# Second set of transpose-turn buffers for the pool layer's closing phase, with the SP, ACT and DVE code that selects between the sets

A Trainium2 kernel in raw Bass, reviewed for correctness before it was run.

## The reference

~~~python
import jax, jax.numpy as jnp
from jax import lax
import numpy as np
D_MODEL = 2048
BATCH = 1
SEQ = 256
DEPTH = 2
PLE_DIM = 256
N_MIXERS = 2
RET_HEADS = 8
RET_QK_DIM = D_MODEL // RET_HEADS
RET_V_DIM = 2 * D_MODEL // RET_HEADS
RET_PROJ = 2 * RET_HEADS * RET_QK_DIM + 2 * RET_HEADS * RET_V_DIM
RET_CHUNK = 128
ROPE_BASE = 10000.0
POOL_WIDTH = 2 * D_MODEL
POOL_WINDOWS = (2, 4, 8, 16)
POOL_GROUPS = len(POOL_WINDOWS)
POOL_GROUP_DIM = POOL_WIDTH // POOL_GROUPS
N_RET_LAYERS = (DEPTH + 1) // 2
N_POOL_LAYERS = DEPTH // 2
NORM_EPS = 1e-6
GN_EPS = 1e-5
kernel_name = "retnet_pool_interleaved_hybrid"
def rms_norm(x, gain):
    x32 = x.astype(jnp.float32)
    y = x32 * lax.rsqrt(jnp.mean(x32 * x32, axis=-1, keepdims=True) + NORM_EPS)
    return (y * gain.astype(jnp.float32)).astype(x.dtype)
def rotate_pairs(x, cos, sin):
    xr = x.reshape(x.shape[:-1] + (x.shape[-1] // 2, 2))
    x0, x1 = xr[..., 0], xr[..., 1]
    out = jnp.stack([x0 * cos - x1 * sin, x1 * cos + x0 * sin], axis=-1)
    return out.reshape(x.shape)
def retention_branch(xn, w_in, w_out):
    b, s, _ = xn.shape
    h, dk, dv, c = RET_HEADS, RET_QK_DIM, RET_V_DIM, RET_CHUNK
    n = s // c
    f32 = jnp.float32
    q, k, v, g = jnp.split(xn @ w_in, [h * dk, 2 * h * dk, 2 * h * dk + h * dv], axis=-1)
    q = q.reshape(b, s, h, dk).astype(f32)
    k = k.reshape(b, s, h, dk).astype(f32)
    v = v.reshape(b, s, h, dv).astype(f32)
    pos = jnp.arange(s, dtype=f32)
    freq = ROPE_BASE ** (-jnp.linspace(0.0, 1.0, dk // 2, dtype=f32))
    ang = pos[:, None] * freq[None, :]
    cos = jnp.cos(ang)[None, :, None, :]
    sin = jnp.sin(ang)[None, :, None, :]
    q = rotate_pairs(q, cos, sin)
    k = rotate_pairs(k, cos, sin) * (dk ** -0.5)
    log_gamma = jnp.log1p(-(2.0 ** (-5.0 - jnp.arange(h, dtype=f32))))
    idx = jnp.arange(c, dtype=f32)
    diff = idx[:, None] - idx[None, :]
    inner_decay = jnp.where(diff[None] >= 0,
                            jnp.exp(jnp.maximum(diff, 0.0)[None] * log_gamma[:, None, None]),
                            0.0)
    q_decay = jnp.exp((idx + 1.0)[:, None] * log_gamma[None, :])
    k_decay = jnp.exp((c - 1.0 - idx)[:, None] * log_gamma[None, :])
    chunk_decay = jnp.exp(c * log_gamma)
    qc = q.reshape(b, n, c, h, dk)
    kc = k.reshape(b, n, c, h, dk)
    vc = v.reshape(b, n, c, h, dv)
    scores = jnp.einsum('bnihd,bnjhd->bnhij', qc, kc) * inner_decay
    y_inner = jnp.einsum('bnhij,bnjhv->bnihv', scores, vc)
    def step(state, inp):
        q_n, k_n, v_n = inp
        y = jnp.einsum('bihd,bhdv->bihv', q_n, state) * q_decay[None, :, :, None]
        state = state * chunk_decay[None, :, None, None] + jnp.einsum(
            'bjhd,bjhv->bhdv', k_n * k_decay[None, :, :, None], v_n)
        return state, y
    state0 = jnp.zeros((b, h, dk, dv), f32)
    _, y_cross = lax.scan(step, state0, (jnp.moveaxis(qc, 1, 0), jnp.moveaxis(kc, 1, 0),
                                         jnp.moveaxis(vc, 1, 0)))
    y = (y_inner + jnp.moveaxis(y_cross, 0, 1)).reshape(b, s, h, dv)
    mu = jnp.mean(y, axis=-1, keepdims=True)
    var = jnp.mean(jnp.square(y - mu), axis=-1, keepdims=True)
    y = ((y - mu) * lax.rsqrt(var + GN_EPS)).reshape(b, s, h * dv).astype(xn.dtype)
    return (jax.nn.silu(g) * y) @ w_out
def pool_branch(xn, w_in, w_group, scale, w_out):
    b, s, _ = xn.shape
    u, g = jnp.split(xn @ w_in, 2, axis=-1)
    u32 = u.astype(jnp.float32)
    csum = jnp.cumsum(u32, axis=1)
    t = jnp.arange(s)
    outs = []
    for gi, w in enumerate(POOL_WINDOWS):
        lo, hi = gi * POOL_GROUP_DIM, (gi + 1) * POOL_GROUP_DIM
        c_g = csum[..., lo:hi]
        c_lag = jnp.pad(c_g, ((0, 0), (w, 0), (0, 0)))[:, :s]
        cnt = jnp.minimum(t + 1, w).astype(jnp.float32)[None, :, None]
        outs.append((c_g - c_lag) / cnt - u32[..., lo:hi])
    d = jnp.stack(outs, axis=2).astype(xn.dtype)
    mixed = jnp.einsum('bsgc,gce->bsge', d, w_group).reshape(b, s, POOL_WIDTH) * scale
    return (mixed * jax.nn.silu(g)) @ w_out
def setup_inputs(seed: int = 0) -> dict:
    key = jax.random.key(seed)
    ks = jax.random.split(key, 16)
    nrm = jax.random.normal
    f32 = jnp.float32
    x = nrm(ks[0], (BATCH, SEQ, D_MODEL), f32)
    p = nrm(ks[1], (DEPTH, BATCH, SEQ, PLE_DIM), f32)
    ret_norm = 1.0 + 0.02 * nrm(ks[2], (N_RET_LAYERS, D_MODEL), f32)
    ret_w_in = nrm(ks[3], (N_RET_LAYERS, D_MODEL, RET_PROJ), f32) * D_MODEL ** -0.5
    ret_w_out = nrm(ks[4], (N_RET_LAYERS, RET_HEADS * RET_V_DIM, D_MODEL), f32) * (RET_HEADS * RET_V_DIM) ** -0.5
    pool_norm = 1.0 + 0.02 * nrm(ks[5], (N_POOL_LAYERS, D_MODEL), f32)
    pool_w_in = nrm(ks[6], (N_POOL_LAYERS, D_MODEL, 2 * POOL_WIDTH), f32) * D_MODEL ** -0.5
    pool_w_group = nrm(ks[7], (N_POOL_LAYERS, POOL_GROUPS, POOL_GROUP_DIM, POOL_GROUP_DIM), f32) * POOL_GROUP_DIM ** -0.5
    pool_scale = 1.0 + 0.1 * nrm(ks[8], (N_POOL_LAYERS, POOL_WIDTH), f32)
    pool_w_out = nrm(ks[9], (N_POOL_LAYERS, POOL_WIDTH, D_MODEL), f32) * POOL_WIDTH ** -0.5
    ple_norm = 1.0 + 0.02 * nrm(ks[10], (DEPTH, D_MODEL), f32)
    ple_w_gate = nrm(ks[11], (DEPTH, D_MODEL, D_MODEL), f32) * D_MODEL ** -0.5
    ple_w_proj = nrm(ks[12], (DEPTH, PLE_DIM, D_MODEL), f32) * PLE_DIM ** -0.5
    final_norm = 1.0 + 0.02 * nrm(ks[13], (D_MODEL,), f32)
    return {"x": x, "p": p, "ret_norm": ret_norm, "ret_w_in": ret_w_in, "ret_w_out": ret_w_out,
            "pool_norm": pool_norm, "pool_w_in": pool_w_in, "pool_w_group": pool_w_group,
            "pool_scale": pool_scale, "pool_w_out": pool_w_out, "ple_norm": ple_norm,
            "ple_w_gate": ple_w_gate, "ple_w_proj": ple_w_proj, "final_norm": final_norm}
def reference(x, p, ret_norm, ret_w_in, ret_w_out, pool_norm, pool_w_in, pool_w_group,
              pool_scale, pool_w_out, ple_norm, ple_w_gate, ple_w_proj, final_norm):
    h = x
    for i in range(DEPTH):
        j = i // N_MIXERS
        if i % N_MIXERS == 0:
            h = h + retention_branch(rms_norm(h, ret_norm[j]), ret_w_in[j], ret_w_out[j])
        else:
            h = h + pool_branch(rms_norm(h, pool_norm[j]), pool_w_in[j], pool_w_group[j],
                                pool_scale[j], pool_w_out[j])
        gate = jax.nn.sigmoid(rms_norm(h, ple_norm[i]) @ ple_w_gate[i])
        h = h + gate * (p[i] @ ple_w_proj[i])
    return rms_norm(h, final_norm)
_drawn_inputs = setup_inputs
def setup_inputs(seed=0):
    import zlib
    import numpy as np
    out = dict(_drawn_inputs(seed))
    spreads = {}
    factors = {'ret_norm': 2.847, 'pool_norm': 5.36, 'ple_norm': 50.847, 'final_norm': 7.686}
    for name, (base, spread) in spreads.items():
        noise = np.random.default_rng([zlib.crc32(name.encode()), seed]).standard_normal(out[name].shape)
        drawn = base * np.exp(spread * noise) if base else spread * noise
        out[name] = __import__('jax').numpy.asarray(drawn.astype(out[name].dtype))
    for name, factor in factors.items():
        out[name] = (out[name] * factor).astype(out[name].dtype)
    return out
~~~

## The kernel before

This version failed with a data race:

~~~text
RaceCondition: Single-core race (core 0)
WRITE(halves_p_82) without proper synchronization with prior op READ(halves_p_82) that updates halvesT_landed to 1008, but this WRITE only waited on halvesT_landed >= 992. The prior op is SDMA packets on HWDGE queue of SP (qSPDynamicHW) engines 0,1,2,3,4,5,6,7,8,9,10,11,12,13,14,15 (#332 on engine 0).
Prior Instruction I-684 :  SP DmaTransposeAnt out=[dt.uint16@halvesT_p_83_set:[[2048, 128], [256, 8], [1, 128]]] in=[dt.uint16@halves_p_82_set:[[2048, 128], [1, 1024]]] tile_src_rows=16 tile_src_cols=128  update:S[halvesT_landed]+=16
Current Instruction I-5637 : ACT TensorCopy wait:S[h_ready]>=10 out=[dt.uint16@halves_p_82_set:[[2048, 128], [1, 1024]]] in=[dt.uint16@h_set+1024:[[8192, 128], [1, 2], [2, 512]]]  update:S[halves_ready]++1
~~~

Parts that the change does not touch are left out, as marked.

~~~python
from contextlib import ExitStack
import concourse.bass as bass
from concourse import mybir
F32 = mybir.dt.float32
F32R = mybir.dt.float32r
I32 = mybir.dt.int32
U16 = mybir.dt.uint16
ALU = mybir.AluOpType
ACT = mybir.ActivationFunctionType
AX = mybir.AxisListType
P = 128
D = 2048
TT = 2
SEQ = TT * P
COL = 512
NC = D // COL
KD = D // P
HEADS = 8
DK = D // HEADS
WINDOWS = (2, 4, 8, 16)
GROUPS = len(WINDOWS)
GDIM = 2 * D // GROUPS
KG = GDIM // P
KP = 2
NORM_EPS = 1e-6
GN_EPS = 1e-5
UNIT = 2
PIECE = 4
RING = 4
RAW = 4
KD_U = KD // UNIT
RO_U = COL // P // UNIT
PO_U = KG // UNIT
HEAD_U = 3 * KD_U + NC * RO_U
GROUP_U = 4 * KD_U + 2 * PO_U + NC * PO_U
EMB_U = NC
GATE_U = NC * KD_U
RET0 = 0
RET1 = 3 * KD_U
CLOSE_A = RET1 + (HEADS - 1) * HEAD_U
POOL0 = CLOSE_A + EMB_U + NC * RO_U + GATE_U
POOL1 = POOL0 + 4 * KD_U + 2 * PO_U
CLOSE_B = POOL1 + (GROUPS - 1) * GROUP_U
UNITS = CLOSE_B + EMB_U + NC * PO_U + GATE_U
PIECES = UNITS * UNIT // PIECE
STAGES = 5
MAGIC = 0x5F3759DF
NEWTON = 3
LAST = ((0, 0, COL, "C"), (1, 0, COL, "C"))
RS_STEPS = 3 + 3 * NEWTON
HEAD_STEPS = 3 + RS_STEPS
O_RET = (HEADS - 2) * NC
WARM = 18
PAD = WINDOWS[-1] // 2
WINDOW_STEPS = 5
U_FIRST = (KD_U + 3, 2 * KD_U + 3)
U_LATER = (2 * KD_U - 2, 3 * KD_U - 2)
LANDING = 7
TURNS = 2 * (HEADS - 1)
Z0 = EMB_U + NC * RO_U
Z1 = EMB_U + NC * PO_U
H_TURNS = (tuple((2, c, Z0 + KD_U * (c + 1) + 6, Z0 + KD_U * (c + 1) + (13 if c < 2 else 11)) for c in range(NC - 1)),
           tuple((3, c, EMB_U + PO_U * (c + 1) + 3, join) for c, join in enumerate((Z1 - 3, Z1 + 1, Z1 + 4))))
BY_PE = [(1, c) for c in range(NC)] + [(2, c) for c in range(NC - 1, NC)] + [(3, c) for c in range(NC - 1, NC)]
POOL_TURNS = TURNS + len(H_TURNS[0])
CLOSE_TURNS = POOL_TURNS + 4 * GROUPS - 2
LATE = 3
LAST_X = 6
FIRST = [(p, k) for k in range(4) for p in "AC"] + [("A", k) for k in range(4, KD_U)] + [("C", k) for k in range(4, KD_U)]
FIRST_X = {FIRST.index(("A", k)): k for k in range(1, KD_U)}
# ... lines 71 to 76 left out
    def wait(self):
        self.eng.wait_ge(self.sem, self.base + self.n)
def trunk(nc, stream, first0, first1, x, xT, pT, gains, pool_scale, final_gain, rope, decay, wider, counts, ident, out):
    with ExitStack() as ctx:
        def sb(name, shape, dt):
            return ctx.enter_context(nc.sbuf_tensor(name, shape, dt))
        def sem(name):
            return ctx.enter_context(nc.semaphore(name))
        idn = sb("idn", [P, P], F32)
        gain = sb("gain", [P, STAGES - 1, KD], F32)
        pscale = sb("pscale", [P, GROUPS * KG], F32)
        ssq = sb("ssq", [P, STAGES, TT, NC], F32)
        rs = sb("rs", [P, STAGES, TT], F32)
        stats = sb("stats", [P, TT, 6], F32)
        mv = sb("mv", [P, TT, 2], F32)
        rstd = sb("rstd", [P, TT], F32)
        nx2 = sb("nx2", [P, TT], F32)
        nt2 = sb("nt2", [P, TT], F32)
        ni2 = sb("ni2", [P, TT], I32)
        junk = sb("junk", [P, TT, COL], mybir.dt.bfloat16)
        warm = sb("warm", [P, 1], F32)
        ssq_end = [ssq[:, STAGES - 1, t, NC - 1:NC] for t in range(TT)]
        LINE = 512
        sb("line_pad", [P, (-nc.sbuf_base % LINE) // 32 * 8], F32)
        w_raw = sb("w_raw", [P, RAW, PIECE * COL], F32)
        w_hi = sb("w_hi", [P, RING, UNIT * COL], F32R)
        w_lo = sb("w_lo", [P, RING, UNIT * COL], F32R)
        xa_hi = sb("xa_hi", [P, KD, SEQ], F32R)
        xa_lo = sb("xa_lo", [P, KD, SEQ], F32R)
        oT0 = nc.sbuf_base
        oT_hi = sb("oT_hi", [P, KG, SEQ], F32R)
        oT_lo = sb("oT_lo", [P, KG, SEQ], F32R)
        h = sb("h", [P, TT, D], F32)
        emb0 = nc.sbuf_base
        emb = sb("emb", [P, TT, D], F32)
        def turn_buffers(name, a, b, c):
            return (nc.alloc_sbuf_tensor_at("halves" + name, [P, TT, 2, COL], U16, offset=a),
                    nc.alloc_sbuf_tensor_at("halvesT" + name, [P, 2 * COL // P, SEQ], U16, offset=b),
                    nc.alloc_sbuf_tensor_at("words" + name, [P, COL // P, SEQ], F32, offset=c))
        in_emb = turn_buffers("_e", emb0, emb0 + 4096, emb0 + 8192)
        words = in_emb[2]
        pT_hi = sb("pT_hi", [P, 2, KP, SEQ], F32R)
        pT_lo = sb("pT_lo", [P, 2, KP, SEQ], F32R)
        sig0 = nc.sbuf_base
        sig = sb("sig", [P, TT, COL], F32)
        p_raw = sig[:].rearrange("p t (k n) -> p t k n", n=SEQ)
        ARENA_KB = 48
        arena0 = nc.sbuf_base
        assert arena0 % LINE == 0
        sb("arena", [P, ARENA_KB * 256], F32)
        def at(name, kb, shape, dt):
            return nc.alloc_sbuf_tensor_at(name, shape, dt, offset=arena0 + kb * 1024)
        ropec = at("ropec", 0, [P, TT, DK], F32)
        ropes = at("ropes", 4, [P, TT, DK], F32)
        dec = at("dec", 8, [P, HEADS, SEQ], F32)
        qk = at("qk", 16, [P, TT, COL], F32)
        qk2 = at("qk2", 20, [P, TT, COL], F32)
        pr = at("pr", 20, [P, SEQ + P], F32)
        pr_hi = at("pr_hi", 22, [P, SEQ + P], F32R)
        qkT_hi = at("qkT_hi", 24, [P, 4, SEQ], F32R)
        qkT_lo = at("qkT_lo", 28, [P, 4, SEQ], F32R)
        v_hi = at("v_hi", 32, [P, TT, COL], F32R)
        v_lo = at("v_lo", 36, [P, TT, COL], F32R)
        xT_raw = at("xT_raw", 24, [P, KD * SEQ], F32)
        first = nc.alloc_sbuf_tensor_at("first", [P, KD + UNIT * (SEQ + COL)], F32, offset=emb0 + 8192)
        gain0 = first[:, 0:KD]
        x_first = [first[:, KD + b * (SEQ + COL):KD + b * (SEQ + COL) + SEQ] for b in range(UNIT)]
        w_first = [first[:, KD + b * (SEQ + COL) + SEQ:KD + (b + 1) * (SEQ + COL)] for b in range(UNIT)]
        def x_cols(k0, k1):
            return slice(k0 * SEQ, k1 * SEQ)
        yn = at("yn", 40, [P, TT, COL], F32)
        pr_lo = at("pr_lo", 44, [P, SEQ + P], F32R)
        xb_hi = at("xb_hi", 0, [P, KD, SEQ], F32R)
        xb_lo = at("xb_lo", 16, [P, KD, SEQ], F32R)
        u = at("u", 0, [P, TT, COL], F32)
        uT = at("uT", 4, [P, 4, SEQ], F32)
        dT_hi = at("dT_hi", 8, [P, KG, SEQ], F32R)
        dT_lo = at("dT_lo", 16, [P, KG, SEQ], F32R)
        gm = at("gm", 24, [P, 2, TT, COL], F32)
        sums = [nc.alloc_sbuf_tensor_at(f"sums{i}", [P, 4, PAD + SEQ], F32,
                                        offset=arena0 + 32 * 1024 + i * 4 * (PAD + SEQ) * 4) for i in range(2)]
        d_tmp = sums[0][:, :, PAD:]
        wide = at("wide", 43, [P, GROUPS * (GROUPS - 1)], F32)
        inv = at("inv", 44, [P, GROUPS, SEQ], F32)
        fgain = at("fgain", 32, [P, D], F32)
        half_oT = KG // 2 * SEQ * 4
        in_close = (turn_buffers("_r", oT0 + half_oT, oT0 + KG * SEQ * 4 + half_oT, arena0 + 32 * 1024),
                    turn_buffers("_p", arena0 + 40 * 1024, arena0 + 44 * 1024, sig0))
        acc = {n: [ctx.enter_context(nc.psum_tensor(f"acc{n}{t}", [P, COL], F32)) for t in range(TT)] for n in "ABC"}
        side = [ctx.enter_context(nc.psum_tensor(f"side{b}", [P, COL], F32)) for b in range(2)]
        w_landed = [sem(f"w_landed{s}") for s in range(RAW)]
        first_landed = [sem(f"first_landed{b}") for b in range(UNIT)]
        xT_landed = [sem(f"xT_landed{c}") for c in range(NC)]
        first_hi = sem("first_hi")
        first_lo = sem("first_lo")
        x0_hi = sem("x0_hi")
        x0_ready = sem("x0_ready")
        zero_ready = sem("zero_ready")
        gain_landed = sem("gain_landed")
        x_landed = [sem(f"x_landed{c}") for c in range(NC)]
        p_landed = sem("p_landed")
        rope_landed = sem("rope_landed")
        dec_landed = sem("dec_landed")
        idn_landed = sem("idn_landed")
        pscale_landed = sem("pscale_landed")
        inv_landed = sem("inv_landed")
        fgain_landed = sem("fgain_landed")
        stored = sem("stored")
        hi_ready = sem("hi_ready")
        lo_ready = sem("lo_ready")
        unit_used = sem("unit_used")
        p_hi = sem("p_hi")
        p_split = sem("p_split")
        hT_done = sem("hT_done")
        hT_hi = sem("hT_hi")
        xT_ready = sem("xT_ready")
        ssq_ready = sem("ssq_ready")
        rs_ready = sem("rs_ready")
        qk_read = sem("qk_read")
        qk_ready = sem("qk_ready")
        qkT_done = sem("qkT_done")
        qkT_hi_ready = sem("qkT_hi_ready")
        qkT_ready = sem("qkT_ready")
        st_done = sem("st_done")
        halves_ready = sem("halves_ready")
        halvesT_landed = sem("halvesT_landed")
        words_ready = sem("words_ready")
        turn_begun = sem("turn_begun")
        pr_whole = sem("pr_whole")
# ... lines 206 to 242 left out
        def _(sp):
# ... lines 244 to 252 left out
                sp.dma_start(xT_raw[:, cols], xT[:, cols]).then_inc(xT_landed[c], 16)
            rounds = stream.rearrange("(i s) p n -> i s p n", s=RAW)
            def next_round(i, s):
                sp.wait_ge(lo_ready, i * (2 * RAW) + (2 * s + 2 - 2 * RAW))
                sp.dma_start(w_raw[:, s, :], rounds[i, s, :, :]).then_inc(w_landed[s], 16)
            piece(1)
            xT_part(1)
            x_chunk(0)
            piece(2)
            x_chunk(1)
            piece(3)
            xT_part(2)
            x_chunk(2)
            next_round(1, 0)
            x_chunk(3)
            xT_part(3)
            next_round(1, 1)
            sp.dma_start(ropec[:], rope[0]).then_inc(rope_landed, 16)
            sp.dma_start(ropes[:], rope[1]).then_inc(rope_landed, 16)
            next_round(1, 2)
            next_round(1, 3)
            def transpose_halves(bufs):
                for t in range(TT):
                    sp.dma_start_transpose(bufs[1][:, :, t * P:(t + 1) * P],
                                           bufs[0][:, t, :, :].rearrange("p two n -> p (two n)")).then_inc(halvesT_landed, 16)
            def pieces(u0, u1, loop, n, turns, bufs):
                for q in range(u0 // 2, u1 // 2):
                    for j, u in enumerate(turns):
                        if u == 2 * q - u0:
                            sp.wait_ge(halves_ready, n + (2 * j + 2))
                            sp.sem_inc(turn_begun, 1)
                            transpose_halves(bufs[j])
                    next_round(loop + q // RAW, q % RAW)
            pieces(2 * 2 * RAW, RET1, 0, 0, (), ())
            with sp.Fori(1, HEADS) as hd:
                pieces(RET1, RET1 + HEAD_U, (hd - 1) * (HEAD_U // (2 * RAW)), hd * 4 - 4, (12, 20), [in_emb] * 2)
            pieces(CLOSE_A, POOL0, 0, 2 * TURNS, [H_TURNS[0][c][2] + 8 for c in range(2)], [in_close[0]] * 2)
            pieces(POOL0, POOL1, 0, 2 * TURNS + 4, (H_TURNS[0][2][2] + 8 - (POOL0 - CLOSE_A), 20, 28), [in_close[0], in_emb, in_emb])
            with sp.Fori(1, GROUPS) as g:
                pieces(POOL1, POOL1 + GROUP_U, (g - 1) * (GROUP_U // (2 * RAW)), g * 8 + (2 * POOL_TURNS - 4), (10, 16, 22, 30),
                       [in_emb] * 4)
            pieces(CLOSE_B, UNITS, 0, 2 * CLOSE_TURNS, [at_u + 9 for _stage, _c, at_u, _join in H_TURNS[1]], [in_close[1]] * 3)
            sp.wait_ge(out_v, 2)
            sp.wait_ge(out_a, 2)
            sp.dma_start(out[0:P, :], emb[:, 0, :]).then_inc(stored, 16)
            sp.wait_ge(out_v, 3)
            sp.wait_ge(out_a, 3)
            sp.dma_start(out[P:, 0:2 * COL], emb[:, 1, 0:2 * COL]).then_inc(stored, 16)
            sp.wait_ge(out_v, 4)
            sp.dma_start(out[P:, 3 * COL:], emb[:, 1, 3 * COL:]).then_inc(stored, 16)
            sp.wait_ge(stored, 4 * 16)
        @block.gpsimd
        def _(pool):
            pool.wait_ge(xT_landed[NC - 1], 16)
            pool.dma_start(idn[:], ident).then_inc(idn_landed, 16)
            pool.dma_start(gain[:], gains).then_inc(gain_landed, 16)
            pool.dma_start(pscale[:], pool_scale).then_inc(pscale_landed, 16)
            pool.wait_ge(rope_landed, 32)
            pool.dma_start(dec[:], decay).then_inc(dec_landed, 16)
            pool.dma_start(p_raw, pT).then_inc(p_landed, 16)
            pool.wait_ge(yT_done, 1)
            pool.dma_start(wide[:], wider).then_inc(inv_landed, 16)
            pool.dma_start(inv[:], counts).then_inc(inv_landed, 16)
            pool.wait_ge(d_ready, 2 * GROUPS)
            pool.dma_start(fgain[:], final_gain).then_inc(fgain_landed, 16)
        @block.tensor
        def _(pe):
            def products(t, s, pair, hi, lo, k0, first, last, a=0, n=COL):
                for b in range(UNIT):
                    xh = hi[:, k0 + b, t * P:(t + 1) * P]
                    xl = lo[:, k0 + b, t * P:(t + 1) * P]
                    wh = w_hi[:, s, b * COL + a:b * COL + a + n]
                    wl = w_lo[:, s, b * COL + a:b * COL + a + n]
                    pe.matmul(acc[pair][t][:, 0:n], xh, wh, start=first and b == 0, stop=False)
                    pe.matmul(acc[pair][t][:, 0:n], xh, wl, start=False, stop=False)
                    mm = pe.matmul(acc[pair][t][:, 0:n], xl, wh, start=False, stop=last and b == UNIT - 1)
                return mm
            def unit(u, base, pair, hi, lo, k0, first, last, seg=0):
                pe.wait_ge(lo_ready, base + (u + 1))
                for t in range(TT):
                    mm = products(t, (seg + u) % RING, pair, hi, lo, k0, first, last)
                mm.then_inc(unit_used, 1)
            def transpose4(src, tiles):
                for j in range(4):
                    for t in range(TT):
                        mm = pe.transpose(side[j // 2][:, (j % 2) * SEQ + t * P:(j % 2) * SEQ + (t + 1) * P],
                                          src(t)[:, tiles + j * P:tiles + (j + 1) * P], idn[:])
                return mm
            def h_transposes(stage, c):
# ... lines 342 to 388 left out
            def first_head():
                first_units()
                for u, (pair, k) in enumerate(FIRST):
                    if u in FIRST_X:
                        pe.wait_ge(x0_ready, (k + 1) * UNIT)
# ... lines 394 to 540 left out
            with pe.Fori(1, HEADS) as hd:
                head(hd, hd * HEAD_U + (RET1 - HEAD_U))
            close(0, CLOSE_A, CLOSE_A % RING, RO_U)
            group(0, POOL0, True, POOL0 % RING)
            with pe.Fori(1, GROUPS) as g:
                group(g, g * GROUP_U + (POOL1 - GROUP_U), False, POOL1 % RING)
            close(1, CLOSE_B, CLOSE_B % RING, PO_U)
            for i, (t, a, n, pair) in enumerate(LAST):
                for k in range(KD_U - RING, KD_U):
                    if i == 0:
                        pe.wait_ge(lo_ready, UNITS - KD_U + k + 1)
                    mm = products(t, (UNITS - KD_U + k) % RING, pair, xb_hi, xb_lo, k * UNIT, False, k == KD_U - 1, a, n)
                mm.then_inc(tile_done, 1)
        @block.scalar
        def _(act):
            def split_hi(u, base, seg, landings):
                r = (seg + u) % (2 * RAW)
                if u % 2 == 0:
                    act.wait_ge(w_landed[r // 2], landings(u))
                if not (isinstance(base, int) and base + u < RING):
                    act.wait_ge(unit_used, base + (u + 1 - RING))
                act.copy(w_hi[:, r % RING, :], w_raw[:, r // 2, (r % 2) * 1024:(r % 2 + 1) * 1024]).then_inc(hi_ready, 1)
            def landed(base):
                return lambda u: ((base + u) // (2 * RAW) + 1) * 16
            def squares(stage, c):
                if stage * NC + c:
                    act.wait_ge(ssq_ready, stage * NC + c)
                if stage == 0:
                    act.wait_ge(x_landed[c], 16)
                for t in range(TT):
                    sq = act.activation(junk[:, t, :], h[:, t, c * COL:(c + 1) * COL],
                                        ACT.Square, accum_out=ssq[:, stage, t, c:c + 1])
                sq.then_inc(ssq_ready, 1)
            def stream_hi(stage, c):
                hi = xb_hi if stage % 2 else xa_hi
                if (stage, c) in BY_PE:
                    act.wait_ge(hT_done, BY_PE.index((stage, c)) + 1)
                for j in range(4):
                    k = 4 * c + j
                    src = side[j // 2][:, (j % 2) * SEQ:(j % 2 + 1) * SEQ]
                    if (stage, c) not in BY_PE:
                        src = in_close[stage // 3][2][:, j, :]
                    cp = act.activation(hi[:, k, :], src, ACT.Copy, scale=gain[:, stage, k:k + 1])
                    if j % 2:
                        cp.then_inc(hT_hi, 1)
            def x0_hi_part(k):
                act.wait_ge(xT_landed[k // 4], 16)
                if k == UNIT:
                    act.wait_ge(x0_ready, UNIT)
                act.activation(xa_hi[:, k, :], xT_raw[:, x_cols(k, k + 1)], ACT.Copy, scale=gain0[:, k:k + 1]).then_inc(x0_hi, 1)
            def first_units_hi():
                for u in range(2):
                    for b in range(UNIT):
                        if u == 0:
                            act.wait_ge(first_landed[b], 16)
                        if u == 1 and b == 0:
                            act.wait_ge(w_landed[0], 16)
                        i = u * UNIT + b
                        act.copy(w_hi[:, u, b * COL:(b + 1) * COL], w_first[b] if u == 0 else w_raw[:, 0, i * COL:(i + 1) * COL]
                                 ).then_inc((first_hi, hi_ready)[b], 1)
            def v_hi_part(hd, done):
                act.wait_ge(unit_used, done)
                for t in range(TT):
                    act.activation(v_hi[:, t, :], acc["C"][t][:], ACT.Copy, scale=rs[:, 0, t:t + 1]).then_inc(v_hi_ready, 1)
            def pr_hi_part(hd):
                act.wait_ge(pr_whole, hd + 1)
                act.copy(pr_hi[:], pr[:]).then_inc(pr_hi_ready, 1)
            def halves_of(src, bufs):
                for t in range(TT):
                    act.copy(bufs[0][:, t, :, :], src[:, t, :].bitcast(U16).rearrange("p (n two) -> p two n", two=2)
                             ).then_inc(halves_ready, 1)
            def words_of(n, bufs, dst):
                act.wait_ge(halvesT_landed, n * (16 * TT) + 16 * TT)
                for i in range(2):
                    act.copy(dst[:].bitcast(U16).rearrange("p k (n two) -> p two k n", two=2)[:, i, :, :],
                             bufs[1][:, 4 * i:4 * i + 4, :]).then_inc(words_ready, 1)
            def h_halves(stage, c):
                act.wait_ge(h_ready, NC * (stage - 1) + c + 1)
                halves_of(h[:, :, c * COL:(c + 1) * COL], in_close[stage // 3])
            def h_words(stage, c, turn):
                bufs = in_close[stage // 3]
                if stage > 1 and c:
                    act.wait_ge(xT_ready, NC * (stage - 1) + c)
                words_of(turn, bufs, bufs[2])
                act.wait_ge(words_ready, turn * 2 + 2)
                stream_hi(stage, c)
            def qk_halves(hd):
                act.wait_ge(qk_ready, hd + 1)
                halves_of(qk, in_emb)
            def qk_words(hd):
                act.wait_ge(yT_ready, hd)
                words_of(hd * 2 - 1, in_emb, words)
                act.wait_ge(words_ready, hd * 4)
                for b in range(2):
                    act.copy(qkT_hi[:, 2 * b:2 * b + 2, :], words[:, 2 * b:2 * b + 2, :]).then_inc(qkT_hi_ready, 1)
            def y_halves(hd):
                act.wait_ge(y_gated, hd + 1)
                halves_of(yn, in_emb)
            def y_words(hd):
                act.wait_ge(qkT_ready, hd + 1)
                words_of(hd * 2, in_emb, words)
                act.wait_ge(words_ready, hd * 4 + 2)
                for b in range(2):
                    act.copy(oT_hi[:, 2 * b:2 * b + 2, :], words[:, 2 * b:2 * b + 2, :]).then_inc(yT_hi, 1)
            def qkT_hi_part(hd):
                act.wait_ge(qkT_done, hd + 1)
                for b in range(2):
                    act.copy(qkT_hi[:, 2 * b:2 * b + 2, :], side[b][:].rearrange("p (k n) -> p k n", n=SEQ)
                             ).then_inc(qkT_hi_ready, 1)
            def g_sigmoid(hd, done):
                act.wait_ge(unit_used, done)
                for t in range(TT):
                    act.activation(sig[:, t, :], acc["B"][t][:], ACT.Sigmoid, scale=rs[:, 0, t:t + 1]).then_inc(sig_ready, 1)
            def y_hi_part(hd):
                act.wait_ge(yT_done, 1)
                for b in range(2):
                    act.copy(oT_hi[:, 2 * b:2 * b + 2, :], side[b][:].rearrange("p (k n) -> p k n", n=SEQ)
                             ).then_inc(yT_hi, 1)
            def emb_out(layer, c, base):
                act.wait_ge(unit_used, base + c + 1)
                for t in range(TT):
                    cp = act.copy(emb[:, t, c * COL:(c + 1) * COL], acc["AC"[c % 2]][t][:])
# ... lines 663 to 677 left out
            def u_halves(n):
                act.wait_ge(u_ready, n + 1)
                halves_of(u, in_emb)
            def uT_part(n, turn):
                if not (isinstance(n, int) and n == 0):
                    act.wait_ge(d_scaled, n)
                words_of(turn, in_emb, uT)
            def m_halves(n, c):
                act.wait_ge(m_ready, n + 1)
                halves_of(gm[:, c, :, :], in_emb)
            def m_words(n, k0, c, turn):
                if c:
# ... lines 690 to 745 left out
            def group(g, base, first, seg, landings):
# ... lines 747 to 750 left out
                for u in range(4 * KD_U + 2 * PO_U + o):
# ... lines 752 to 754 left out
                    if first and u == 5:
                        finished(2 * NC - 1, 2)
                    if first and H_TURNS[0] and u == LATE:
                        h_words(2, NC - 2, POOL_TURNS - 1)
                    if first and u == LAST_X:
# ... lines 760 to 771 left out
                    if u == 2 * KD_U + 2:
                        u_part(n2 + 1, "C", base + 2 * KD_U)
                    for i, at_u in enumerate(turns):
                        if u == at_u:
                            u_halves(n2 + i)
                        if u == at_u + LANDING:
                            uT_part(n2 + i, turn + (i if first else i + 2))
                        if u == at_u + LANDING + WINDOW_STEPS + 1:
                            d_hi_part(n2 + i, i)
                    if u == 3 * KD_U + o + 2:
# ... lines 782 to 784 left out
            def close(layer, base, ou):
                seg = base % (2 * RAW)
                turn0 = (TURNS, CLOSE_TURNS)[layer]
                for u in range(EMB_U + NC * ou + GATE_U):
                    split_hi(u, base, seg, landed(base))
# ... lines 790 to 798 left out
                    for c in range(NC):
                        if u == c + 3:
                            emb_out(layer, c, base)
                        if u == ((Z0 + 4, Z0 + 5, Z0 + 6, Z0 + 7), (Z1 - 7, Z1 - 2, Z1 + 2, Z1 + 7))[layer][c]:
                            finished(2 * layer * NC + c, 2 * layer + 1)
                        if u == EMB_U + ou * (c + 1) + 3 and (2 * layer + 1, c) in BY_PE and not (H_TURNS[layer] and layer):
                            stream_hi(2 * layer + 1, c)
                        z = EMB_U + NC * ou + KD_U * (c + 1)
# ... lines 807 to 814 left out
                        if u == z + 4 and layer == 0 and (2, c) in BY_PE:
                            stream_hi(2, c)
                    for i, (stage, c, at_u, join) in enumerate(H_TURNS[layer]):
                        if u == join:
                            h_words(stage, c, turn0 + i)
                        if u == at_u:
                            h_halves(stage, c)
                    if H_TURNS[1] and layer == 1 and u == Z1 + 5:
                        stream_hi(3, NC - 1)
            act.dma_start(first[:, KD + SEQ + COL:], first1).then_inc(first_landed[1], 16)
# ... lines 825 to 835 left out
            with act.Fori(1, GROUPS) as g:
                group(g, g * GROUP_U + (POOL1 - GROUP_U), False, POOL1 % 8,
                      lambda u: g * (GROUP_U // 8 * 16) + ((POOL1 - GROUP_U + u) // 8 + 1) * 16)
            close(1, CLOSE_B, PO_U)
            def last_sigmoid(i):
                t, a, n, pair = LAST[i]
# ... lines 842 to 865 left out
        @block.vector
        def _(dve):
            own = Steps(dve, dve_step)
            def split_lo(u, base, seg):
                r = (seg + u) % (2 * RAW)
                dve.wait_ge(hi_ready, base + (u + 1))
                dve.tensor_tensor(w_lo[:, r % RING, :], w_raw[:, r // 2, (r % 2) * 1024:(r % 2 + 1) * 1024],
                                  w_hi[:, r % RING, :].bitcast(F32), ALU.subtract).then_inc(lo_ready, 1)
            def rsqrt(dst, src, scale, eps):
                w = dst.shape[-1]
                nx, nt, ni = (a[:, 0:w] for a in (nx2, nt2, ni2))
                own.mark(dve.tensor_scalar(nx, src, scale, eps, ALU.mult, ALU.add))
                own.wait()
                own.mark(dve.tensor_scalar(ni, nx.bitcast(I32), 1, None, ALU.logical_shift_right))
                own.wait()
                own.mark(dve.tensor_scalar(dst.bitcast(I32), ni, -1, MAGIC, ALU.mult, ALU.add))
                own.wait()
                for i in range(NEWTON):
                    own.mark(dve.scalar_tensor_tensor(out=nt, in0=dst, scalar=-0.5, in1=nx, op0=ALU.mult, op1=ALU.mult))
                    own.wait()
                    own.mark(dve.tensor_tensor(nt, nt, dst, ALU.mult))
                    own.wait()
                    ins = dve.scalar_tensor_tensor(out=dst, in0=nt, scalar=1.5, in1=dst, op0=ALU.add, op1=ALU.mult)
                    if i < NEWTON - 1:
                        own.mark(ins)
                        own.wait()
                return ins
            def row_scale(stage):
                dve.wait_ge(ssq_ready, NC * (stage + 1))
                own.mark(dve.tensor_reduce(rstd[:], ssq[:, stage, :, :], AX.X, ALU.add))
                own.wait()
                rsqrt(rs[:, stage, :], rstd[:], 1.0 / D, NORM_EPS).then_inc(rs_ready, 1)
                dve.wait_ge(rs_ready, stage + 1)
            def stream_lo(stage, c):
                hi, lo = (xb_hi, xb_lo) if stage % 2 else (xa_hi, xa_lo)
                for j in range(4):
                    k = 4 * c + j
                    if j % 2 == 0:
                        dve.wait_ge(hT_hi, 2 * (NC * (stage - 1) + c) + j // 2 + 1)
                    src = side[j // 2][:, (j % 2) * SEQ:(j % 2 + 1) * SEQ]
                    if (stage, c) not in BY_PE:
                        src = in_close[stage // 3][2][:, j, :]
                    ins = dve.scalar_tensor_tensor(
                        out=lo[:, k, :], in0=src,
                        scalar=gain[:, stage, k:k + 1], in1=hi[:, k, :].bitcast(F32), op0=ALU.mult, op1=ALU.subtract)
                ins.then_inc(xT_ready, 1)
            def x0_lo_part(k):
                dve.wait_ge(x0_hi, k + 1)
                dve.scalar_tensor_tensor(out=xa_lo[:, k, :], in0=x_first[k] if k < UNIT else xT_raw[:, x_cols(k, k + 1)], scalar=gain0[:, k:k + 1],
                                         in1=xa_hi[:, k, :].bitcast(F32), op0=ALU.mult, op1=ALU.subtract
                                         ).then_inc(x0_ready, 1)
            def first_units_lo():
                for u in range(2):
                    for b in range(UNIT):
                        if u == 0:
                            dve.wait_ge(first_landed[b], 16)
                            dve.tensor_scalar(xa_hi[:, b, :], x_first[b], gain0[:, b:b + 1], None, ALU.mult).then_inc(x0_hi, 1)
                            x0_lo_part(b)
                        i = u * UNIT + b
                        dve.wait_ge((first_hi, hi_ready)[b], u + 1)
                        dve.tensor_tensor(w_lo[:, u, b * COL:(b + 1) * COL],
                                          w_first[b] if u == 0 else w_raw[:, 0, i * COL:(i + 1) * COL],
                                          w_hi[:, u, b * COL:(b + 1) * COL].bitcast(F32), ALU.subtract
                                          ).then_inc((first_lo, lo_ready)[b], 1)
            def rotate(hd, done):
                dve.wait_ge(unit_used, done)
                for t in range(TT):
                    heads = acc["A"][t][:].rearrange("p (two d) -> p two d", d=DK)
                    dve.scalar_tensor_tensor(out=qk[:, t, :].rearrange("p (two d) -> p two d", d=DK), in0=heads,
                                             scalar=rs[:, 0, t:t + 1],
                                             in1=ropec[:, t, :].unsqueeze(1).to_broadcast([P, 2, DK]),
                                             op0=ALU.mult, op1=ALU.mult)
                    swapped = acc["A"][t][:].rearrange("p (h i two) -> p h i two", two=2, i=DK // 2)[:, :, :, ::-1]
                    ins = dve.scalar_tensor_tensor(
                        out=qk2[:, t, :].rearrange("p (h i two) -> p h i two", two=2, i=DK // 2), in0=swapped,
                        scalar=rs[:, 0, t:t + 1],
                        in1=ropes[:, t, :].rearrange("p (i two) -> p i two", two=2).unsqueeze(1)
                        .to_broadcast([P, 2, DK // 2, 2]),
                        op0=ALU.mult, op1=ALU.mult)
                ins.then_inc(qk_read, 1)
                dve.wait_ge(qk_read, hd + 1)
                dve.tensor_tensor(qk[:], qk[:], qk2[:], ALU.add).then_inc(qk_ready, 1)
            def decay_scores(hd):
# ... lines 949 to 1099 left out
            def group(g, base, first, seg):
# ... lines 1101 to 1104 left out
                for u in range(4 * KD_U + 2 * PO_U + o):
                    split_lo(u, base, seg)
                    if first and u == 2:
                        add_gated(NC - 1)
                    if first and H_TURNS[0] and u == LATE:
                        stream_lo(2, NC - 2)
                    if first and u == LAST_X:
# ... lines 1112 to 1122 left out
                    for c in range(NC):
                        if not first and u == 2 * KD_U + PO_U * (c + 1) + 2:
# ... lines 1125 to 1128 left out
                            ins.then_inc(o_read, 1)
                    for i, at_u in enumerate(turns):
                        step = u - at_u - LANDING
                        if first and i == 0 and step == 0:
                            dve.wait_ge(inv_landed, 32)
# ... lines 1134 to 1143 left out
            def close(layer, base, ou):
                seg = base % (2 * RAW)
                for u in range(EMB_U + NC * ou + GATE_U):
# ... lines 1147 to 1159 left out
                    for c in range(NC):
                        e = EMB_U + ou * (c + 1)
                        if u == e + 2:
# ... lines 1163 to 1166 left out
                            ins.then_inc(h_ready, 1)
                        if u == e + 3 and (2 * layer + 1, c) in BY_PE and not (H_TURNS[layer] and layer):
                            stream_lo(2 * layer + 1, c)
                        z = EMB_U + NC * ou + KD_U * (c + 1)
# ... lines 1171 to 1176 left out
                        if u == z + 4 and layer == 0 and (2, c) in BY_PE:
                            stream_lo(2, c)
                    for stage, c, at_u, join in H_TURNS[layer]:
                        if u == join:
                            stream_lo(stage, c)
                    if H_TURNS[1] and layer == 1 and u == Z1 + 5:
                        stream_lo(3, NC - 1)
            def final_gain_on(c):
# ... lines 1185 to 1209 left out
            own.base, own.n = 0, start + (GROUPS - 1) * steps
            close(1, CLOSE_B, PO_U)
            last = slice(D - COL, D)
            def last_gated(i):
# ... lines 1214 to 1264 left out
def _tables():
# ... lines 1266 to 1279 left out
    return {
        "rope": rope.astype(f), "decay": decay.astype(f), "wider": np.tile(wider.reshape(1, -1), (P, 1)).astype(f),
        "counts": np.broadcast_to(inv[None], (P, GROUPS, SEQ)).astype(f), "ident": np.eye(P, dtype=f),
    }
def _stream(ret_in, ret_out, pool_in, pool_group, pool_out, gate_w, proj_w):
# ... lines 1285 to 1299 left out
    DV = 2 * DK
# ... lines 1301 to 1322 left out
    chunks(gate_w[1], KD, 0)
    assert n[0] == UNITS
    return stream
def kernel(x, p, ret_norm, ret_w_in, ret_w_out, pool_norm, pool_w_in, pool_w_group, pool_scale, pool_w_out,
# ... lines 1327 to 1352 left out
    args = {k[3:-5]: nc.dram_tensor(k, v.shape, F32, kind="ExternalInput").ap() for k, v in arrays.items()}
    out = nc.dram_tensor("out_dram", (SEQ, D), F32, kind="ExternalOutput").ap()
# ... lines 1355 to 1358 left out
~~~

## The change

In the closing phase of the pool layer, three column blocks of `h` go through the DMA transpose. Each is split into 16-bit halves by ACT, transposed by SP, and joined into words by ACT again. The earlier version had one halves buffer, so ACT overwrote it for block 1 while block 0's transposes could still be reading. The change alternates blocks between two halves/halvesT pairs and places the second pair over `pT_hi` and `pT_lo`, which are idle once the layer's embedding units are done. The words buffer stays shared in `sig`.

~~~diff
--- before.py
+++ after.py
@@ -114,9 +114,11 @@
                     nc.alloc_sbuf_tensor_at("halvesT" + name, [P, 2 * COL // P, SEQ], U16, offset=b),
                     nc.alloc_sbuf_tensor_at("words" + name, [P, COL // P, SEQ], F32, offset=c))
         in_emb = turn_buffers("_e", emb0, emb0 + 4096, emb0 + 8192)
         words = in_emb[2]
+        pT_hi0 = nc.sbuf_base
         pT_hi = sb("pT_hi", [P, 2, KP, SEQ], F32R)
+        pT_lo0 = nc.sbuf_base
         pT_lo = sb("pT_lo", [P, 2, KP, SEQ], F32R)
         sig0 = nc.sbuf_base
         sig = sb("sig", [P, TT, COL], F32)
         p_raw = sig[:].rearrange("p t (k n) -> p t k n", n=SEQ)
@@ -160,9 +162,10 @@
         inv = at("inv", 44, [P, GROUPS, SEQ], F32)
         fgain = at("fgain", 32, [P, D], F32)
         half_oT = KG // 2 * SEQ * 4
         in_close = (turn_buffers("_r", oT0 + half_oT, oT0 + KG * SEQ * 4 + half_oT, arena0 + 32 * 1024),
-                    turn_buffers("_p", arena0 + 40 * 1024, arena0 + 44 * 1024, sig0))
+                    [turn_buffers(f"_p{i}", halves_at, halvesT_at, sig0) for i, (halves_at, halvesT_at) in enumerate(
+                        ((arena0 + 40 * 1024, arena0 + 44 * 1024), (pT_hi0, pT_lo0)))])
         acc = {n: [ctx.enter_context(nc.psum_tensor(f"acc{n}{t}", [P, COL], F32)) for t in range(TT)] for n in "ABC"}
         side = [ctx.enter_context(nc.psum_tensor(f"side{b}", [P, COL], F32)) for b in range(2)]
         w_landed = [sem(f"w_landed{s}") for s in range(RAW)]
         first_landed = [sem(f"first_landed{b}") for b in range(UNIT)]
@@ -290,9 +293,9 @@
             pieces(POOL0, POOL1, 0, 2 * TURNS + 4, (H_TURNS[0][2][2] + 8 - (POOL0 - CLOSE_A), 20, 28), [in_close[0], in_emb, in_emb])
             with sp.Fori(1, GROUPS) as g:
                 pieces(POOL1, POOL1 + GROUP_U, (g - 1) * (GROUP_U // (2 * RAW)), g * 8 + (2 * POOL_TURNS - 4), (10, 16, 22, 30),
                        [in_emb] * 4)
-            pieces(CLOSE_B, UNITS, 0, 2 * CLOSE_TURNS, [at_u + 9 for _stage, _c, at_u, _join in H_TURNS[1]], [in_close[1]] * 3)
+            pieces(CLOSE_B, UNITS, 0, 2 * CLOSE_TURNS, [at_u + 9 for _stage, _c, at_u, _join in H_TURNS[1]], [in_close[1][c % 2] for c in range(3)])
             sp.wait_ge(out_v, 2)
             sp.wait_ge(out_a, 2)
             sp.dma_start(out[0:P, :], emb[:, 0, :]).then_inc(stored, 16)
             sp.wait_ge(out_v, 3)
@@ -578,9 +581,9 @@
                 for j in range(4):
                     k = 4 * c + j
                     src = side[j // 2][:, (j % 2) * SEQ:(j % 2 + 1) * SEQ]
                     if (stage, c) not in BY_PE:
-                        src = in_close[stage // 3][2][:, j, :]
+                        src = (in_close[0] if stage == 2 else in_close[1][0])[2][:, j, :]
                     cp = act.activation(hi[:, k, :], src, ACT.Copy, scale=gain[:, stage, k:k + 1])
                     if j % 2:
                         cp.then_inc(hT_hi, 1)
             def x0_hi_part(k):
@@ -615,11 +618,11 @@
                     act.copy(dst[:].bitcast(U16).rearrange("p k (n two) -> p two k n", two=2)[:, i, :, :],
                              bufs[1][:, 4 * i:4 * i + 4, :]).then_inc(words_ready, 1)
             def h_halves(stage, c):
                 act.wait_ge(h_ready, NC * (stage - 1) + c + 1)
-                halves_of(h[:, :, c * COL:(c + 1) * COL], in_close[stage // 3])
+                halves_of(h[:, :, c * COL:(c + 1) * COL], in_close[0] if stage == 2 else in_close[1][c % 2])
             def h_words(stage, c, turn):
-                bufs = in_close[stage // 3]
+                bufs = in_close[0] if stage == 2 else in_close[1][c % 2]
                 if stage > 1 and c:
                     act.wait_ge(xT_ready, NC * (stage - 1) + c)
                 words_of(turn, bufs, bufs[2])
                 act.wait_ge(words_ready, turn * 2 + 2)
@@ -903,9 +906,9 @@
                     if j % 2 == 0:
                         dve.wait_ge(hT_hi, 2 * (NC * (stage - 1) + c) + j // 2 + 1)
                     src = side[j // 2][:, (j % 2) * SEQ:(j % 2 + 1) * SEQ]
                     if (stage, c) not in BY_PE:
-                        src = in_close[stage // 3][2][:, j, :]
+                        src = (in_close[0] if stage == 2 else in_close[1][0])[2][:, j, :]
                     ins = dve.scalar_tensor_tensor(
                         out=lo[:, k, :], in0=src,
                         scalar=gain[:, stage, k:k + 1], in1=hi[:, k, :].bitcast(F32), op0=ALU.mult, op1=ALU.subtract)
                 ins.then_inc(xT_ready, 1)
~~~

## The check

The check is the build for the chip, then a run in the instruction-level simulator with its race detector on. The run must end, and the outputs must be finite and agree with the reference within bounds. The ways it can end:

A. it passes
B. a data race: two accesses to the same memory (SBUF, PSUM or DRAM) that nothing orders, a PSUM bank conflict among them
C. a semaphore race: a wait that different increments can meet, or an increment or clear that is not ordered with a wait and can change what the wait sees
D. deadlock or hang: instructions wait on each other for ever, whether the build finds the cycle, the simulator stops, or the run times out
E. NaN or inf turns up in an output or on the way
F. wrong values: finite, but they differ from the reference by more than the check allows
G. a read of memory that was never written or still holds another tile's data, or an access out of bounds
H. the build refuses the kernel: no space, an operand or instruction that the hardware rules do not allow, or a check of the builder such as low-precision accumulation
I. the chip stops the program with an error

## The review, before the run

**Numbers.** `PO_U` = 4, `EMB_U` = 4 and `Z1` = 20, so `H_TURNS[1]` writes halves at units 11, 15 and 19 and joins at 17, 21 and 24. `CLOSE_TURNS` = 31. `halvesT_landed` is 992 before these turns, and they bring it to 1024, 1056 and 1088.

**Space and alignment: safe.** halves and halvesT are 4096 bytes per partition, and so are `pT_hi` and `pT_lo`. Every `sb` buffer after `line_pad` is a multiple of 512 bytes, so the transpose destinations are aligned. The names `_p0` and `_p1` are distinct.

**`pT_hi` as halves_p1: safe.** PE last reads it in units 0–3 of the close. ACT passes `act.wait_ge(unit_used, base + c + 1)` for c = 3, and `split_hi` at unit 15 waits for base+12. Both precede the write.

**`pT_lo` as halvesT_p1: safe.** SP writes it only after `sp.wait_ge(halves_ready, n + (2 * j + 2))`. ACT raises that semaphore after the waits above.

**Reuse of halves_p0 and halvesT_p0 by block 2: safe.** ACT joins block 0 at unit 17, waiting on both transposes and then on `words_ready`. It writes the halves again only at unit 19. SP's block 2 transposes wait for that write, so the reported race is closed.

**Shared words in `sig`: safe.** Before rewriting, ACT waits `xT_ready >= NC * (stage - 1) + c`, so DVE has finished the previous block. `words_p0` and `words_p1` name the same bytes, so reading through `in_close[1][0]` is correct. The gate's sigmoid follows gate matmuls that need block 2's streams.

**Indexing and progress: safe.** SP's list, `h_halves` and `h_words` all pick set `c % 2`. SP triggers fall at 20, 24 and 28, all even, so each is reached. Issuing a turn needs `lo_ready` at base+12, +16 and +20, all reachable before the matching join. No cycle was found.

**Least trusted: `halvesT_landed`, still one semaphore for both sets.** With one halves buffer and properly ordered turns, a new turn could not start before ACT had waited for the previous one. That holds in the visible schedules of the first close and the pool groups. Two sets remove that order here.

- SP issues block 1's transposes at offset 24. By then it has waited `lo_ready` base+16 and `halves_ready` 66.
- Both can be met once ACT has finished unit 15's `split_hi` and block 1's `halves_of`.
- ACT's wait for block 0, `act.wait_ge(halvesT_landed, n * (16 * TT) + 16 * TT)` with value 1024, comes at unit 17. Nothing visible orders block 1's increments after it.
- Blocks 0 and 1 can therefore both be in flight, up to 64 increments, while the wait asks for 32 above 992.

Each transpose runs on 16 DMA engines that add one each. The Trainium skill's "DMA: Bandwidth & Descriptors" states that two in-flight DMAs sharing a semaphore can satisfy an earlier threshold before the earlier DMA has fully landed. It advises one semaphore per in-flight slot. An engine ahead into block 1 can stand in for one still owing block 0, and ACT would then read partly written halvesT_p0.

The same pattern repeats for block 1. Its wait for 1056 is at unit 21, while SP may issue block 2 after `lo_ready` base+20. Other loads use a semaphore per slot or chunk (`w_landed[s]`, `xT_landed[c]`, `x_landed[c]`), and `rope_landed` and `inv_landed` are waited on only at their full totals.

The old race stopped the run at ACT's unit 15 write, before the wait at unit 17 was reached, so this ambiguity was not yet exercised. Two things could save the version. The checker may treat one SP queue as completing in order, or hidden code may use `turn_begun` to order the turns.

**Numerics.** The halves-and-words path is a bit copy, so values are unchanged if the order holds.

Chances: A 31%, B 11%, C 51%, D 2%, E 1%, F 2%, G 1%, H 1%, I 0%.

Forecast: C

## The result

The version failed with a semaphore race.

~~~text
SemaphoreRace: Activation (I-5648) waits for semaphore $145 halvesT_landed >= 1024, which can be met by SP (I-687) (incremented it to 1008), SP (I-688) (incremented it to 1024) and also by SP (I-695) (incremented it to 1040), SP (I-696) (incremented it to 1056): on hardware the wait may pass after either.
~~~

## The repair

A later version passed the same check. Against the failing version:

~~~diff
--- before.py
+++ after.py
@@ -233,18 +233,19 @@
         mT_ready = sem("mT_ready")
         fin_ready = sem("fin_ready")
         out_v = sem("out_v")
         out_a = sem("out_a")
         tile_done = sem("tile_done")
         z_tile = sem("z_tile")
         ssq_tile = sem("ssq_tile")
         rs_tile = sem("rs_tile")
         fin_tile = sem("fin_tile")
+        second_landed = sem("second_landed")
         h_tile = sem("h_tile")
         dve_step = sem("dve_step")
         block = ctx.enter_context(nc.Block())
         @block.sync
         def _(sp):
             def x_chunk(c):
                 sp.dma_start(h[:, :, c * COL:(c + 1) * COL],
                              x[:, c * COL:(c + 1) * COL].rearrange("(t p) d -> p t d", p=P)).then_inc(x_landed[c], 16)
             def piece(s):
@@ -268,29 +269,29 @@
             x_chunk(2)
             next_round(1, 0)
             x_chunk(3)
             xT_part(3)
             next_round(1, 1)
             sp.dma_start(ropec[:], rope[0]).then_inc(rope_landed, 16)
             sp.dma_start(ropes[:], rope[1]).then_inc(rope_landed, 16)
             next_round(1, 2)
             next_round(1, 3)
-            def transpose_halves(bufs):
+            def transpose_halves(bufs, landing):
                 for t in range(TT):
                     sp.dma_start_transpose(bufs[1][:, :, t * P:(t + 1) * P],
-                                           bufs[0][:, t, :, :].rearrange("p two n -> p (two n)")).then_inc(halvesT_landed, 16)
+                                           bufs[0][:, t, :, :].rearrange("p two n -> p (two n)")).then_inc(landing, 16)
             def pieces(u0, u1, loop, n, turns, bufs):
                 for q in range(u0 // 2, u1 // 2):
                     for j, u in enumerate(turns):
                         if u == 2 * q - u0:
                             sp.wait_ge(halves_ready, n + (2 * j + 2))
                             sp.sem_inc(turn_begun, 1)
-                            transpose_halves(bufs[j])
+                            transpose_halves(bufs[j], halvesT_landed if bufs[j] is not in_close[-1][-1] else second_landed)
                     next_round(loop + q // RAW, q % RAW)
             pieces(2 * 2 * RAW, RET1, 0, 0, (), ())
             with sp.Fori(1, HEADS) as hd:
                 pieces(RET1, RET1 + HEAD_U, (hd - 1) * (HEAD_U // (2 * RAW)), hd * 4 - 4, (12, 20), [in_emb] * 2)
             pieces(CLOSE_A, POOL0, 0, 2 * TURNS, [H_TURNS[0][c][2] + 8 for c in range(2)], [in_close[0]] * 2)
             pieces(POOL0, POOL1, 0, 2 * TURNS + 4, (H_TURNS[0][2][2] + 8 - (POOL0 - CLOSE_A), 20, 28), [in_close[0], in_emb, in_emb])
             with sp.Fori(1, GROUPS) as g:
                 pieces(POOL1, POOL1 + GROUP_U, (g - 1) * (GROUP_U // (2 * RAW)), g * 8 + (2 * POOL_TURNS - 4), (10, 16, 22, 30),
                        [in_emb] * 4)
@@ -606,31 +607,35 @@
                 for t in range(TT):
                     act.activation(v_hi[:, t, :], acc["C"][t][:], ACT.Copy, scale=rs[:, 0, t:t + 1]).then_inc(v_hi_ready, 1)
             def pr_hi_part(hd):
                 act.wait_ge(pr_whole, hd + 1)
                 act.copy(pr_hi[:], pr[:]).then_inc(pr_hi_ready, 1)
             def halves_of(src, bufs):
                 for t in range(TT):
                     act.copy(bufs[0][:, t, :, :], src[:, t, :].bitcast(U16).rearrange("p (n two) -> p two n", two=2)
                              ).then_inc(halves_ready, 1)
-            def words_of(n, bufs, dst):
-                act.wait_ge(halvesT_landed, n * (16 * TT) + 16 * TT)
+            def words_of(n, bufs, dst, apart=False):
+                if apart:
+                    act.wait_ge(second_landed, 16 * TT)
+                else:
+                    act.wait_ge(halvesT_landed, n * (16 * TT) + 16 * TT)
                 for i in range(2):
                     act.copy(dst[:].bitcast(U16).rearrange("p k (n two) -> p two k n", two=2)[:, i, :, :],
                              bufs[1][:, 4 * i:4 * i + 4, :]).then_inc(words_ready, 1)
             def h_halves(stage, c):
                 act.wait_ge(h_ready, NC * (stage - 1) + c + 1)
                 halves_of(h[:, :, c * COL:(c + 1) * COL], in_close[0] if stage == 2 else in_close[1][c % 2])
             def h_words(stage, c, turn):
                 bufs = in_close[0] if stage == 2 else in_close[1][c % 2]
                 if stage > 1 and c:
                     act.wait_ge(xT_ready, NC * (stage - 1) + c)
-                words_of(turn, bufs, bufs[2])
+                words_of(turn - (stage == 3 and c == 2), bufs, (in_close[0] if stage == 2 else in_close[1][0])[2],
+                         stage == 3 and c == 1)
                 act.wait_ge(words_ready, turn * 2 + 2)
                 stream_hi(stage, c)
             def qk_halves(hd):
                 act.wait_ge(qk_ready, hd + 1)
                 halves_of(qk, in_emb)
             def qk_words(hd):
                 act.wait_ge(yT_ready, hd)
                 words_of(hd * 2 - 1, in_emb, words)
                 act.wait_ge(words_ready, hd * 4)
~~~

## Which parts matter

Each of these was run through the same check:

- only the part of the repair at lines 242 to 242 (from `h_tile = sem("h_tile")`) of the failing version: failed with a semaphore race, as before
- the repair without its part at lines 627 to 627 (from `words_of(turn, bufs, bufs[2])`) of the failing version: read memory that it had not written, or went out of bounds ("RuntimeError: Attempt to read data for sbuf tensor words_p0_84 (id: 68) accessed memory that's potentially conflicting with /   - words_p1_87 (line 115, ")

## Why

**The fault.** The change gave the pool layer's closing turns two halves/halvesT pairs. Every transpose still signals one semaphore: `transpose_halves` ends in `.then_inc(halvesT_landed, 16)`, and `words_of` waits with `act.wait_ge(halvesT_landed, n * (16 * TT) + 16 * TT)`.

`CLOSE_TURNS` is 31, so 31 × 32 = 992 increments precede this phase. Block 0 brings the semaphore to 1008 and 1024, and block 1 to 1040 and 1056. These are the four values in the message. ACT's wait for block 0 is 31 × 32 + 32 = 1024.

ACT writes block 0's halves at unit 11 and block 1's at unit 15, but joins block 0 only at unit 17. SP issues block 1's transposes once `halves_ready` is 66 and its earlier loads have passed `lo_ready` base+16. Both can be met before ACT reaches unit 17. The two blocks' transposes can then be in flight together, and block 1's increments can make up the 1024 while part of block 0 is still owed. The earlier version had the same units, SP triggers and semaphore, and its data race was reported first. The change closed that race and left this one in place.

The same ambiguity threatened the 1056 wait, because block 2's halves are written at unit 19 and block 1 is joined at unit 21. No run shows that separately.

**The repair.** Block 1 gets its own semaphore. SP's line `halvesT_landed if bufs[j] is not in_close[-1][-1] else second_landed` sends the second set's increments there. `act.wait_ge(second_landed, 16 * TT)` waits for 32, and only block 1's two transposes ever increment it.

`halvesT_landed` then carries blocks 0 and 2 alone. `turn - (stage == 3 and c == 2)` lowers block 2's wait to 32 × 32 + 32 = 1056. Block 2 cannot be issued until ACT writes its halves at unit 19, after passing the 1024 wait at unit 17. Each wait now has one set of possible increments, so this cures the fault.

The declaration `second_landed = sem("second_landed")` is necessary, but alone it failed as before, since nothing used it.

**A second fault underneath.** `words_p0` and `words_p1` are two tensors at `sig0`. In the failing version `words_of(turn, bufs, bufs[2])` writes block 1's words under the name `words_p1`, while `stream_hi` and `stream_lo` read through `in_close[1][0]`, which is `words_p0`. The repair without that line failed on a read of `words_p0_84` conflicting with `words_p1_87`. The new destination `(in_close[0] if stage == 2 else in_close[1][0])[2]` writes and reads under one name. The semaphore race at block 0's wait was reported first, which hid this.

**Not settled.** The replaced line carries three changes: the turn index, the destination and the `apart` flag. No run separates them. By arithmetic, with the old index block 2 would wait for 1088 while the repaired SP code reaches only 1056; that run stopped at the memory error, so such a hang was not seen.

## On a chip

The semaphore fault could do harm: the Trainium skill's "DMA: Bandwidth & Descriptors" says a transfer's engines finish independently and reports stale partitions on trn2 when two DMAs in flight shared a semaphore, so ACT could join partly transposed halves into wrong words of `h`. The `words_p0`/`words_p1` conflict looks like an objection of the simulator only, since by the code both names cover the same bytes at `sig0` and the `xT_ready` wait orders the rewrite; nothing shown tests that on a chip.

## The review in hindsight

The forecast was right. The deciding step was to ask whether a new turn could start before ACT had waited for the previous one: "Two sets remove that order here." Strictly, the earlier version's schedule already lacked that order, which is why it raced on the halves; two sets made the overlap legal for the data alone. It then set SP's earliest issue of block 1 against ACT's wait for 1024 at unit 17, and noted that the old race had stopped the run before that wait. Its hedge that left-out code might use `turn_begun` to order the turns is answered by the result: nothing ordered them.

There is one real flaw. The review closed the shared words buffer with "`words_p0` and `words_p1` name the same bytes, so reading through `in_close[1][0]` is correct." It checked addresses and order but not ownership. The simulator refuses this read, of bytes that belong to another tensor, and the repair without its line 627 failed on exactly this read.

The code showed it. `turn_buffers(f"_p{i}", halves_at, halvesT_at, sig0)` allocates a second words tensor on the same offset, `h_words` writes `bufs[2]` of set `c % 2`, and for these blocks `stream_hi` reads set 0. With block 1 in set 1, the writer and the reader use different names. G at 1% was too low for a fault that was present but masked.

## What to carry to other kernels

When a buffer is doubled so that two transfers can overlap, check the semaphore that counts them: ordered reuse of the single buffer may have been all that kept the next transfer's increments apart from the earlier one's wait. As the Trainium skill's "DMA: Bandwidth & Descriptors" advises, give each in-flight slot its own semaphore, then recompute every later threshold on the old one. Where two tensors are laid over the same bytes, write and read each value under one name. A run that stops at the first fault says nothing about code after it.
